# A change to a kernel

A Trainium2 kernel in Tile. Each change is traced through the code before it is run; then its result is given, and at the end why.

## The inputs

From the reference program:

~~~python
D_MODEL = 1024
BATCH = 1
SEQ = 1024
DEPTH = 2
N_A_LAYERS = DEPTH // 2
N_B_LAYERS = DEPTH - N_A_LAYERS
RET_HEADS = 4
RET_QK_DIM = 256
RET_V_DIM = 512
RET_WIDTH = RET_HEADS * RET_V_DIM
RET_QK_WIDTH = RET_HEADS * RET_QK_DIM
RET_CHUNK = 128
ROPE_BASE = 10000.0
SB_HEADS = 8
SB_QK_DIM = 128
SB_V_DIM = 256
SB_QK_WIDTH = SB_HEADS * SB_QK_DIM
SB_WIDTH = SB_HEADS * SB_V_DIM
SB_BLOCK = 128
EPS = 1e-6
kernel_name = "yoco_retention_stickbreaking_hybrid"
_drawn_inputs = setup_inputs
def setup_inputs(seed: int = 0) -> dict:
    key = jax.random.key(seed)
    ks = jax.random.split(key, 12)
    d = D_MODEL
    ret_in_cols = 2 * RET_QK_WIDTH + 2 * RET_WIDTH
    sb_in_cols = SB_QK_WIDTH + SB_WIDTH
    kv_cols = SB_QK_WIDTH + SB_WIDTH
    def gain(k, shape):
        return 1.0 + 0.02 * jax.random.normal(k, shape, jnp.float32)
    def dense(k, shape, fan_in):
        return jax.random.normal(k, shape, jnp.float32) * (fan_in ** -0.5)
    return {
        "x": jax.random.normal(ks[0], (BATCH, SEQ, d), jnp.float32),
        "ret_norm_pre": gain(ks[1], (N_A_LAYERS, d)),
        "ret_w_in": dense(ks[2], (N_A_LAYERS, d, ret_in_cols), d),
        "ret_w_out": dense(ks[3], (N_A_LAYERS, RET_WIDTH, d), RET_WIDTH),
        "ret_norm_post": gain(ks[4], (N_A_LAYERS, d)),
        "kv_norm": gain(ks[5], (d,)),
        "w_kv": dense(ks[6], (d, kv_cols), d),
        "sb_norm_pre": gain(ks[7], (N_B_LAYERS, d)),
        "sb_w_in": dense(ks[8], (N_B_LAYERS, d, sb_in_cols), d),
        "sb_w_out": dense(ks[9], (N_B_LAYERS, SB_WIDTH, d), SB_WIDTH),
        "sb_norm_post": gain(ks[10], (N_B_LAYERS, d)),
    }
def setup_inputs(seed=0):
    import zlib
    import numpy as np
    out = dict(_drawn_inputs(seed))
    spreads = {}
    factors = {'ret_norm_post': 3.309, 'kv_norm': 4.223, 'sb_norm_pre': 4.375, 'sb_norm_post': 5.052}
    for name, (base, spread) in spreads.items():
        noise = np.random.default_rng([zlib.crc32(name.encode()), seed]).standard_normal(out[name].shape)
        drawn = base * np.exp(spread * noise) if base else spread * noise
        out[name] = __import__('jax').numpy.asarray(drawn.astype(out[name].dtype))
    for name, factor in factors.items():
        out[name] = (out[name] * factor).astype(out[name].dtype)
    return out
~~~

## The kernel

This version passes the check below. Parts that the changes do not touch are left out, as marked.

~~~python
import math
from contextlib import ExitStack
import numpy as np
import concourse.bass as bass
import concourse.tile as tile
from concourse import mybir
from concourse._compat import with_exitstack
F32 = mybir.dt.float32
F32R = mybir.dt.float32r
AF = mybir.ActivationFunctionType
ALU = mybir.AluOpType
D = 1024
SEQ = 1024
HT = 512
NH = 4
QK = 256
VD = 512
NPAIR = 4
EPS = 1e-6
GAMMA = [math.exp(math.log1p(-(2.0 ** (-5.0 - h)))) for h in range(NH)]
SKEW = 2
LEAD = 2
QSCALE = 1.0 / math.sqrt(128.0)
G_PRE, G_POST, G_KV, G_SB, G_SBPOST = range(5)
@with_exitstack
def trunk(ctx, tc, xT, wts, gains, trig, ident_in, cols, out):
    nc = tc.nc
    sb = ctx.enter_context(tc.tile_pool(name="sb", bufs=1))
    ps = ctx.enter_context(tc.tile_pool(name="ps", bufs=1, space=bass.MemoryType.PSUM))
    dr = ctx.enter_context(tc.tile_pool(name="dr", bufs=1, space=bass.MemoryType.DRAM))
    BUFS = dict(xh=8, tab=2, wraw=6, whl=3, S=2, qk=1, v=4, vo=4, oT=1, A=5, sgn=2, AT=3,
                ko=2, sg=4, f2=6, acc=2, small=24, col=8, sc0=1, sc1=1, sc2=1, sc3=1, ma=2, mb=2, z=2, o=2)
    cnt = [0]
    def S(tag, shape, dt=F32):
        cnt[0] += 1
        return sb.tile([128] + list(shape), dt, tag=tag, name=f"{tag}{cnt[0]}", bufs=BUFS[tag])
    def PS(tag):
        cnt[0] += 1
        return ps.tile([128, 512], F32, tag=tag, name=f"p{tag}{cnt[0]}", bufs=BUFS[tag])
    def DRAM(name, dt):
        return dr.tile([128, 1024], dt, tag=name, name=name)
    def hl(tag):
        return S(tag, [2, 512], F32R)
    def f32(ap):
        return ap.bitcast(F32)
    def dma(dst, src, eng=nc.sync):
        eng.dma_start(dst.bitcast(F32), src.bitcast(F32))
    keep = tc.keep_in_program_order
    V, A_, G, MM = nc.vector, nc.scalar, nc.gpsimd, nc.tensor.matmul
    gn = sb.tile([128, 48], F32, name="gn")
    dma(gn[:, 0:40], gains)
    cc = sb.tile([128, 32], F32, name="cc")
    mhalf = sb.tile([128, 8], F32, name="mhalf")
    V.memset(mhalf[:], -0.5)
    warm = sb.tile([128, 8], F32, name="warm")
    A_.activation(warm[:], mhalf[:], AF.Sigmoid)
    ident = sb.tile([128, 128], F32, name="ident")
    identr = sb.tile([128, 128], F32R, name="identr")
    onesr = sb.tile([128, 128], F32R, name="onesr")
    ones = sb.tile([128, 128], F32, name="ones")
    V.memset(ones[:], 1.0)
    banks4 = ("ma", "ma", "mb", "mb")
    def late_constants():
        dma(ident[:], ident_in)
        dma(cc[:], cols)
        V.tensor_copy(identr[:], ident[:])
        V.tensor_copy(onesr[:], ones[:])
    def gcol(which, c):
        return gn[:, which * 8 + c:which * 8 + c + 1]
    def unit(idx, gain=None):
        w = S("whl", [2, 1024], F32R)
        for c in range(2):
            o = 512 * c
            raw = S("wraw", [512])
            dma(raw[:], wts[idx, :, o:o + 512])
            for a, b, g in [(p[0] - o, p[1] - o, p[2]) for p in gain if o <= p[0] < o + 512] if gain else [(0, 512, None)]:
                split((w[:, 0, o + a:o + b], w[:, 1, o + a:o + b]), raw[:, a:b], g)
        return w
    def mm3(p, lh, ll, rh, rl, start, stop, goes_on=False):
        kw = dict(skip_group_check=True) if goes_on else {}
        MM(p, lh, rh, start=start, stop=False, **kw)
        MM(p, lh, rl, start=False, stop=False, **kw)
        MM(p, ll, rh, start=False, stop=stop, **kw)
    class Chunks(list):
        def __init__(self, chunks, pre=None):
            super().__init__(chunks)
            self.pre = pre
        def __getitem__(self, i):
            x = super().__getitem__(i)
            return Chunks(x, None if i.start else self.pre) if isinstance(i, slice) else x
        def __add__(self, other):
            turn = self[-2]
            def both():
                other.pre()
                turn()
            return Chunks(list(self)[:-2] + [both, self[-1]] + list(other), self.pre)
    def ahead(n, make):
        box = {}
        def get(u):
            if u < n and u not in box:
                box[u] = make(u)
            return box.get(u)
        return get
    def proj(base, xh, typ, evac, gain=None):
        box = {}
        get = ahead(4, lambda kk: unit(base + kk, gain(kk) if gain else None))
        def chunk(j):
            kk, half, c = j // 4, j // 2 % 2, j % 2
            i = 2 * kk + c
            if j == 0:
                box["b"] = [PS(n) for n in banks4]
            w, x, banks = get(kk), xh[i], box["b"]
            if j % 4 == LEAD:
                get(kk + 1)
            for b in (2 * half, 2 * half + 1):
                bl = slice(128 * b, 128 * b + 128)
                if typ == "N":
                    n = slice(512 * c + 128 * b, 512 * c + 128 * b + 128)
                    mm3(banks[b][:], w[:, 0, n], w[:, 1, n], x[:, 0, :], x[:, 1, :], i == 0, i == 7)
                else:
                    n = slice(512 * c, 512 * c + 512)
                    mm3(banks[b][:], x[:, 0, bl], x[:, 1, bl], w[:, 0, n], w[:, 1, n], i == 0, i == 7)
            if j >= 12 and c:
                evac(2 * half, banks)
        return Chunks([lambda j=j: chunk(j) for j in range(16)], lambda: get(0))
    def outproj(base, oT, y_d, first, acc=None, tags=None):
        box = {}
        get = ahead(4, lambda ng: unit(base + ng))
        def sum_so_far(c):
            y = S("f2", [512])
            if not first:
                dma(y[:], y_d[c])
            return y
        sums = ahead(8, sum_so_far)
        def chunk(j):
            c, half = divmod(j, 2)
            ng, b = divmod(c, 2)
            w = get(ng)
            if j % 4 == LEAD:
                get(ng + 1)
            if half == 0:
                box["p"] = PS(tags[c % 4] if tags and c < 4 else banks4[c % 4])
                sums(c)
                if not first:
                    sums(c + 1)
                    sums(c + 2)
            p, y = box["p"], sums(c)
            for e in (2 * half, 2 * half + 1):
                n = slice(256 * e + 128 * b, 256 * e + 128 * b + 128)
                mm3(p[:], w[:, 0, n], w[:, 1, n], oT()[e][:, 0, :], oT()[e][:, 1, :], e == 0, e == 3)
            if half == 0:
                return
            if first:
                A_.activation(y[:], p[:], AF.Copy)
            else:
                V.tensor_tensor(y[:], p[:], y[:], ALU.add)
            dma(y_d[c], y[:])
            if acc is not None:
                sumsq(acc, y[:], c)
        return Chunks([lambda j=j: chunk(j) for j in range(16)], lambda: get(0))
    def merge(main, *sides, nxt=None):
        done = [0] * len(sides)
        for i, m in enumerate(main):
            if nxt and nxt.pre and i == len(main) - 2:
                nxt.pre()
            m()
            for k, (steps, lead, tail) in enumerate(sides):
                n = len(main) - lead - tail
                upto = min(len(steps), len(steps) * max(0, i + 1 - lead) // n)
                while done[k] < upto:
                    steps[done[k]]()
                    done[k] += 1
    def sumsq(acc, src, c):
        if c == 0:
            acc.append(S("acc", [512]))
            A_.activation(acc[0][:], src, AF.Square)
        else:
            t = S("f2", [512])
            A_.activation(t[:], src, AF.Square)
            G.tensor_tensor(acc[0][:], acc[0][:], t[:], ALU.add)
    def rstd_col(acc):
        p = PS("z")
        for b in range(4):
            MM(p[:, b:b + 1], acc[:, 128 * b:128 * b + 128], ones[:, 0:1], start=True, stop=True)
        ms = S("small", [4])
        V.tensor_scalar(ms[:], p[:, 0:4], 1.0 / D, EPS, ALU.mult, ALU.add)
        col = S("col", [4])
        G.tensor_tensor(col[:], ms[:], mhalf[:, 0:4], ALU.pow)
        return col
    def diag(col):
        d = hl("sgn")
        for b in range(4):
            n = slice(128 * b, 128 * b + 128)
            V.tensor_scalar(d[:, 0, n], ident[:], col[:, b:b + 1], None, ALU.mult)
            V.scalar_tensor_tensor(d[:, 1, n], ident[:], col[:, b:b + 1], f32(d[:, 0, n]), ALU.mult, ALU.subtract)
        return d
    def keep_row(d):
        p = PS("z")
        for l in range(2):
            MM(p[:], onesr[:], d[:, l, :], start=l == 0, stop=l == 1)
        row = S("acc", [512])
        A_.activation(row[:], p[:], AF.Copy)
        return row
    def split(dst, src, scale=None):
        if scale is None:
            A_.activation(dst[0], src, AF.Copy)
            V.tensor_tensor(dst[1], src, f32(dst[0]), ALU.subtract)
        else:
            A_.activation(dst[0], src, AF.Copy, scale=scale)
            V.scalar_tensor_tensor(dst[1], src, scale, f32(dst[0]), ALU.mult, ALU.subtract)
    def flat(x):
        return x[:, :, :].rearrange("p a b -> p (a b)")
    st_d = [[DRAM(f"st{h}{d}", F32R) for d in range(2)] for h in range(NH)]
    y_d = [[dr.tile([128, 512], F32, tag=f"y{t}{c}", name=f"y{t}{c}") for c in range(8)] for t in range(2)]
    h_d = [[DRAM(f"h{t}{c}", F32) for c in range(4)] for t in range(2)]
    k_d = [DRAM(f"k{h}", F32R) for h in range(8)]
    v_d = [[DRAM(f"v{p}{b}", F32R) for b in range(4)] for p in range(NPAIR)]
    class Ctx:
        pass
    xp = xT.rearrange("(c k p) t -> k p c t", c=2, k=4, p=128)
    def a_load(t, i, tag):
        raw = S(tag, [1024])
        dma(raw[:].rearrange("p (c t) -> p c t", c=2), xp[i][:, :, HT * t:HT * t + HT])
        return raw
    def a_prep(t):
        X = Ctx()
        X.xh, X.T, X.raw = [None] * 8, [None] * 4, [None] * 4
        X.cos, X.sin = S("tab", [512]), S("tab", [512])
        def tables():
            dma(X.cos[:], trig[0, :, HT * t:HT * t + HT])
            dma(X.sin[:], trig[1, :, HT * t:HT * t + HT])
        tags = ["A"] * 5 + ["AT"] * 3
        def norm(k):
            i, c = k % 4, k // 4
            if t and c == 0:
                X.raw[i] = a_load(t, i, "S")
                if i == 3:
                    tables()
            src = X.raw[i][:, 512 * c:512 * c + 512]
            V.scalar_tensor_tensor(src, src, gcol(G_PRE, k), X.row[:], ALU.mult, ALU.mult)
            x = X.xh[k] = hl("xh")
            split((x[:, 0, :], x[:, 1, :]), src)
        def sums(i):
            raw = X.raw[i]
            q = [raw[:, 256 * n:256 * n + 256] for n in range(4)]
            X.T[i] = []
            a, b = S("f2", [2, 256]), S("f2", [2, 256])
            V.tensor_tensor(a[:, 0], q[0], q[1], ALU.subtract)
            V.tensor_tensor(a[:, 1], q[2], a[:, 0], ALU.subtract)
            V.tensor_tensor(b[:, 0], q[2], q[0], ALU.subtract)
            V.tensor_tensor(b[:, 1], q[3], a[:, 1], ALU.subtract)
            for f in (a, b):
                x = S(tags.pop(0), [2, 2, 256], F32R)
                split((x[:, :, 0, :], x[:, :, 1, :]), f[:])
                X.T[i] += [x[:, 0], x[:, 1]]
        if t:
            return X, [f for i in range(4) for f in (lambda i=i: norm(i), lambda i=i: norm(4 + i), lambda i=i: sums(i))]
        first = Ctx()
        first.xh = [None] * 8
        def load(k):
            i, c = k % 4, k // 4
# ... lines 262 to 265 left out
            if k == 0:
                first.o = S("oT", [4, 2, 512], F32R)
            if k == 4:
                first.o = S("qk", [4, 2, 512], F32R)
            x = first.xh[k] = first.o[:, k % 4]
            split((x[:, 0, :], x[:, 1, :]), src, gcol(G_PRE, k))
            if k == 0:
                first.acc = S("acc", [512])
                A_.activation(first.acc[:], src, AF.Square)
            else:
                f = S("f2", [512])
                A_.activation(f[:], src, AF.Square)
                V.tensor_tensor(first.acc[:], first.acc[:], f[:], ALU.add)
        def stat1():
            tables()
            first.col = rstd_col(first.acc)
        def stat2():
            first.d = diag(first.col)
        def stat3():
            X.row = keep_row(first.d)
        return X, first, [lambda k=k: load(k) for k in range(8)], \
            [stat1, stat2, stat3] + [lambda k=k: norm(k) for k in range(8)], [lambda i=i: sums(i) for i in range(4)]
    def a_stats(t):
        box = {}
        def sq(i):
            for k in (2 * i - 2, 2 * i - 1):
                if k < 0:
                    continue
                raw = box[k]
                if k == 0:
                    box["acc"] = S("acc", [512])
                    A_.activation(box["acc"][:], raw[:], AF.Square)
                else:
                    A_.activation(raw[:], raw[:], AF.Square)
                    G.tensor_tensor(box["acc"][:], box["acc"][:], raw[:], ALU.add)
            for k in (2 * i, 2 * i + 1):
                if k < 8:
                    raw = box[k] = S("sg", [512])
                    dma(raw[:], xT[128 * k:128 * k + 128, HT * t:HT * t + HT])
        def col():
            box["col"] = rstd_col(box["acc"])
        def dia():
            box["d"] = diag(box["col"])
        def row():
            rowh[0] = keep_row(box["d"])
# ... lines 311 to 321 left out
    class AHead:
        def __init__(self, t, h, X):
            self.t, self.h, self.X, self.base = t, h, X, 16 * h
        def qk(self):
# ... lines 326 to 335 left out
        def vput(self, tb, src, c):
            x = self.v[tb] = hl("v")
            split((x[:, 0, :], x[:, 1, :]), src, c)
        def gput(self, tb, src):
            g = self.sg[tb] = S("sg", [512])
            A_.activation(g[:], src, AF.Sigmoid)
            V.tensor_tensor(g[:], src, g[:], ALU.mult)
        def first_v(self, X):
            self.v = [None] * 4
            def evac(n, bv):
                vc = S("small", [4])
                V.tensor_tensor(vc[:], X.col[:], cc[:, 4 * self.h:4 * self.h + 4], ALU.mult)
                for b in (n, n + 1):
                    self.vput(b, bv[b][:], vc[:, b:b + 1])
            return proj(self.base + 4, X.xh, "V", evac)
        def first_g(self):
            self.sg = [None] * 4
            def evac(n, bg):
                for b in (n, n + 1):
                    self.gput(b, bg[b][:])
            return proj(self.base + 8, self.X.xh, "V", evac)
        def vg(self):
            X, base, h = self.X, self.base, self.h
            self.v, self.sg = [None] * 4, [None] * 4
            box = {"S": [None, None]}
            def left(n, i):
                w = S("whl", [2, 1024], F32R)
                if n == 5:
# ... lines 364 to 366 left out
                    def load(which, kk):
                        raw = S("wraw", [512])
                        dma(raw[:], wts[base + 4 + 4 * which + kk, :, cl])
                        return raw[:]
# ... lines 371 to 390 left out
                return w
            def right(n, kt, tb):
                tl = slice(128 * tb, 128 * tb + 128)
                if n in (1, 2, 3):
                    x, o = X.xh[kt + (0 if n == 1 else 4)], 0 if n == 3 else 256
                    return [x[:, l, o + 128 * tb:o + 128 * tb + 128] for l in range(2)]
                return [X.T[kt][{5: 0, 6: 1, 7: 2, 4: 3}[n]][:, l, tl] for l in range(2)]
            def copy(p):
                c = S("f2", [512])
                A_.activation(c[:], p[:], AF.Copy)
                return c
            def plus(c, p):
                V.tensor_tensor(c[:], p[:], c[:], ALU.add)
                return c[:]
# ... lines 405 to 438 left out
            return Chunks([lambda n=n, i=i, kk=kk: chunk(n, i, kk) for n, i in order for kk in range(2)], lambda: get(0))
        def out(self, y_d, acc=None, tags=None):
            return outproj(self.base + 12, lambda: self.oT, y_d, self.h == 0, acc, tags)
        def scores(self):
# ... lines 443 to 481 left out
            def state_in():
                for d in range(2):
                    s = hl("ko")
                    dma(flat(s), st_d[h][d][:])
                    self.state.append(s)
# ... lines 487 to 508 left out
            def normed():
                ib, p, r, nb = late.pop(0)
                if ib % 2 == 0:
                    self.on2 = S("sgn", [1024])
                on = self.on2[:, 512 * (ib % 2):512 * (ib % 2) + 512]
                A_.activation(on, p[:], AF.Identity, scale=r[:], bias=nb[:])
                self.on.append(on)
# ... lines 516 to 521 left out
        def begin(self):
            steps = self.mix()
            self.left = steps[self.nmix:]
            return steps[:self.nmix]
        def rest(self):
            return self.left if self.nmix else self.mix()
        def tail(self):
            return self.rest() + self.gate(), 1, 4
        def gate(self):
            o = S("qk" if self.h == NH - 1 else "oT", [4, 2, 512], F32R)
            self.oT = [o[:, e] for e in range(4)]
            def step(ib):
                on = self.on[ib]
                V.tensor_tensor(on, on, self.sg[ib][:], ALU.mult)
                pt = PS("z")
                il = slice(128 * ib, 128 * ib + 128)
                for e in range(4):
                    nc.tensor.transpose(pt[:, 128 * e:128 * e + 128], on[:, 128 * e:128 * e + 128], ident[:])
                split((o[:, :, 0, il], o[:, :, 1, il]), pt[:].rearrange("p (e n) -> p e n", e=4))
            return [lambda ib=ib: step(ib) for ib in range(4)]
    def a_post(t, y_d, acc):
        box = {}
        def stat1():
            box["col"] = rstd_col(acc[0])
        def stat2():
            box["d"] = diag(box["col"])
        def row():
            box["rows"] = keep_row(box["d"])
            box["acc"] = S("acc", [512])
        def load(k):
            y, raw = box[k] = pair(k) if t else (S("vo", [512]), S("vo", [512]))
            dma(y[:], y_d[k])
            dma(raw[:], xT[128 * k:128 * k + 128, HT * t:HT * t + HT])
        def add(k):
            c2, c = divmod(k, 2)
            y, raw = box[k]
            V.scalar_tensor_tensor(y[:], y[:], gcol(G_POST, k), box["rows"][:], ALU.mult, ALU.mult)
            (V if t else G).tensor_tensor(y[:], y[:], raw[:], ALU.add)
            dma(h_d[t][c2][:, 512 * c:512 * c + 512], y[:])
        def square(k):
            y, raw = box[k]
            if k == 0:
                A_.activation(box["acc"][:], y[:], AF.Square)
            else:
                A_.activation(raw[:], y[:], AF.Square)
                G.tensor_tensor(box["acc"][:], box["acc"][:], raw[:], ALU.add)
        def stat3():
            colh[t] = rstd_col(box["acc"])
        return [stat1, stat2, row] + in_turn(8, 3 if t else 0, load, add, square) + [stat3]
    def in_turn(n, lead, load, add, square=None):
        def step(k):
            if k == 0:
                for i in range(lead):
# ... lines 575 to 583 left out
    def pair(k):
        if k % 3 == 2:
            return S("tab", [512]), S("tab", [512])
        x = S("S", [2, 512])
        return x[:, 0], x[:, 1]
    def c_prep(t):
        X = Ctx()
        X.xh = [None] * 8
        box = {}
        def load(k):
            c2, c = divmod(k, 2)
            if c == 0:
                raw = box["raw"] = S("A", [2, 512])
                dma(flat(raw), h_d[t][c2][:])
                V.tensor_tensor(raw[:], raw[:], rowh[0][:].unsqueeze(1).broadcast_to([128, 2, 512]), ALU.mult)
            x = X.xh[k] = hl("xh")
            split((x[:, 0, :], x[:, 1, :]), box["raw"][:, c])
        return X, [lambda k=k: load(k) for k in range(8)]
    def c_stats(t):
        box = {}
        def dia():
            box["d"] = diag(colh[t])
        def row():
            rowh[0] = keep_row(box["d"])
        return [dia, row]
    def gkq(kk):
        return [(512 * c + 256 * s, 512 * c + 256 * s + 256, gcol((G_KV, G_SB)[s], 2 * kk + c))
                for c in range(2) for s in range(2)]
    def gone(which):
        return lambda kk: [(512 * c, 512 * c + 512, gcol(which, 2 * kk + c)) for c in range(2)]
    class CPair:
        def __init__(self, t, pr, X):
            self.t, self.pr, self.X, self.base, self.off = t, pr, X, 64 + 16 * pr, HT * t
            self.oT = [None] * 4
            self.A = [[], []]
# ... lines 619 to 632 left out
            def evac(n, bv):
                for b in (n, n + 1):
                    x = S("v", [2, 2, 256], F32R)
                    pv = bv[b][:].rearrange("p (h e) -> p h e", h=2)
                    split((x[:, :, 0, :], x[:, :, 1, :]), pv)
                    self.v.append(x)
                    if self.t == 0:
                        dma(v_d[self.pr][b][:], x[:].rearrange("p h l e -> p (h l e)"))
            return proj(self.base + 4, self.X.xh, "V", evac, gone(G_KV))
        def gproj(self):
            self.sg = []
            def evac(n, bg):
                for b in (n, n + 1):
                    g = S("sg", [512])
                    A_.activation(g[:], bg[b][:], AF.Sigmoid)
                    V.tensor_tensor(g[:], bg[b][:], g[:], ALU.mult)
                    self.sg.append(g)
            return proj(self.base + 8, self.X.xh, "N", evac, gone(G_SB))
        def out(self, y_d, acc=None):
            return outproj(self.base + 12, lambda: self.oT, y_d, self.pr == 0, acc)
        def rows(self, hh):
            box = {}
            def row(tb, part):
# ... lines 656 to 660 left out
                W = off + w
# ... lines 662 to 678 left out
        def tail(self):
            self.gate0()
            st, gate = self.mix(1)
            return st + [gate], 3, 1
        def mix(self, hh):
# ... lines 684 to 686 left out
            box = {}
            def turn(i):
                own, s = blocks[i]
                t0 = s if own else 0
# ... lines 691 to 703 left out
            def mul(i):
# ... lines 705 to 709 left out
                for e in range(2):
                    el = slice(128 * e, 128 * e + 128)
                    mm3(box["po"][e][:, tl], vh[:, el], vl[:, el], at[i][:, 0, tl], at[i][:, 1, tl], i == 0, i == nb - 1)
            def step(i):
                if i < nb:
                    turn(i)
                if i >= SKEW:
                    mul(i - SKEW)
# ... lines 718 to 725 left out
            return [lambda i=i: step(i) for i in range(nb + SKEW)], gate
    def c_post(t, y_d, acc):
        box = {}
        def stat1():
            box["col"] = rstd_col(acc[0])
        def stat2():
            box["d"] = diag(box["col"])
        def row():
            box["rows"] = keep_row(box["d"])
        def load(k):
            c2, c = divmod(k, 2)
            y, raw = box[k] = pair(k)
            dma(y[:], y_d[k])
            dma(raw[:], h_d[t][c2][:, 512 * c:512 * c + 512])
        def add(k):
            y, raw = box[k]
            V.scalar_tensor_tensor(y[:], y[:], gcol(G_SBPOST, k), box["rows"][:], ALU.mult, ALU.mult)
            V.tensor_tensor(y[:], y[:], raw[:], ALU.add)
            dma(out[128 * k:128 * k + 128, HT * t:HT * t + HT], y[:])
        return [stat1, stat2, row] + in_turn(8, 2, load, add)
    def finish(t, P, y_d):
        w = [[None, None] for _ in range(4)]
        hs, y, acc, box = [], [], S("acc", [512]), {}
# ... lines 749 to 757 left out
        def fetch():
            f = S("oT", [8, 512])
            for c in range(8):
                dma(f[:, c], y_d[c])
                y.append(f[:, c])
# ... lines 763 to 788 left out
        def row(th):
            box["row"] = PS("z")
            MM(box["row"][:, :256], ones[:], box["d"][:, :256], start=True, stop=True)
        def write(th, k):
            tl = slice(256 * th, 256 * th + 256)
            h = hs[k // 2][:, 512 * (k % 2) + 256 * th:512 * (k % 2) + 256 * th + 256]
            V.scalar_tensor_tensor(y[k][:, tl], y[k][:, tl], gcol(G_SBPOST, k), box["row"][:, :256], ALU.mult, ALU.mult)
            (G if th == 0 or k in (0, 2, 4) else V).tensor_tensor(y[k][:, tl], y[k][:, tl], h, ALU.add)
            dma(out[128 * k:128 * k + 128, HT * t + 256 * th:HT * t + 256 * th + 256], y[k][:, tl])
        def post(th):
            return [lambda: col(th), lambda: row(th)] + [lambda k=k: write(th, k) for k in range(8)]
# ... lines 800 to 802 left out
    def run():
        phases = [("A", 0), ("A", 1), ("C", 0), ("C", 1)]
        X, first, load, norm, sums = a_prep(0)
        post, pend = [], []
        def go(main, sides=None):
            if pend:
                m, s = pend.pop()
                merge(m, *(s() if s else []), nxt=main)
            if main is not None:
                pend.append((main, sides))
        for ip, (kind, t) in enumerate(phases):
            yd, last = y_d[ip % 2], None
            nxt = phases[ip + 1] if ip + 1 < len(phases) else None
            n0, n1, n2 = 4, 5, 2
            post3 = [post[:n0], post[n0:n0 + n1], post[n0 + n1:n0 + n1 + n2], post[n0 + n1 + n2:]]
# ... lines 818 to 820 left out
            for u in range(4):
                if kind == "A":
                    H = AHead(t, u, X)
                    if u == 0 and ip == 0:
                        main = H.first_v(first)
                        load[0]()
                        for k in range(8):
# ... lines 828 to 833 left out
                            if k > 2:
                                norm[k - 3]()
                        go(H.qk(), lambda: [(norm[5:], 0, 4)])
                        go(H.first_g(), lambda H=H: [(H.scores(), 6, 0), (sums, 0, 6)])
                        H.nmix = 0
                        last = H
                        continue
                    elif u == 0:
                        go(H.qk())
                    else:
                        n = 7 if ip == 0 and u == 1 else 8
                        go(H.qk(), lambda L=last, n=n: [(L.rest(), 0, n), (L.gate(), 18 - n, 2)])
                        held = last.out(yd, None, None if u < 3 else ("ma",) * 4)
                        go(held if u < 3 else held[:4],
                           lambda H=H, L=last, u=u, side=(pre if u == 2 and nxt[0] == "A" else post[:5] if u == 1 else post[7:10] if u == 2 else pre, 0, 2 if u < 3 else 0):
                           [(L.give, 0, 12 if u < 3 else 0), side, (H.scores(), 5, 1) if u < 3 else ([], 0, 0)])
                        held = held[4:]
                    H.nmix = 3 if t else 2
                    go(H.vg(), lambda H=H, u=u, more=post[5:7] if u == 1 else post[10:] if u == 2 else []:
                       [([], 0, 0) if 0 < u < 3 else (H.scores(), 3, 15), (H.begin(), 20, 0), (more, 4, 8)])
                    last = H
                else:
                    P = CPair(t, u, X)
                    if u == 0:
                        go(P.kqproj())
                        go(P.vproj(), lambda P=P: [(P.rows(0), 2, 0), (post3[0], 5, 0)])
                    else:
                        def ends(L=last, more=post3[2] if u == 1 else []):
                            L.gate0()
                            st, gate = L.mix(1)
                            return [(st + [gate], 6, 2), (more, 0, 4)]
                        go(P.kqproj(), ends)
                        held = last.out(yd)
                        if u < 3:
                            go(held + P.vproj(), lambda P=P, more=(post3[3], 4, 0) if u == 1 else (pre, 8, 8): [(P.rows(0), 4, 8), more])
                        else:
                            go(P.vproj(), lambda P=P: [(P.rows(0), 4, 4)])
                    def weigh(P=P, u=u):
                        st, gate = P.mix(0)
                        P.gate0 = gate
                        return [(st + P.rows(1), 5 if u == 0 else 0, 0), (post3[1] if u == 0 else [], 2, 0)]
                    go(P.gproj(), weigh)
                    last = P
            acc = []
            if nxt:
                go(held, lambda L=last: [L.tail(), (load[:n], 0, 0)])
                X, load = (a_prep if nxt[0] == "A" else c_prep)(nxt[1])
                X.row = rowh[0]
                n = len(load) // 2
                go(last.out(yd, acc), lambda L=last, load=load, n=n: [(L.give if kind == "A" else [], 0, 12), (load[n:], 0, 4)])
                post = (a_post if kind == "A" else c_post)(t, yd, acc)
            else:
                go(None)
                prep, fetch, (first, second), post = finish(t, last, yd)
                merge(held, last.tail(), (prep, 0, 0))
                fetch()
                merge(first)
                merge(second, (post(0), 1, 1))
                for s in post(1):
                    s()
    with tc.manual_schedule(engines={mybir.EngineType.DVE}):
        run()
def _shape_constants():
    half = QK // 2
    inv = (np.float32(1.0) / (np.float32(10000.0) ** (np.arange(half, dtype=np.float32) / np.float32(half)))).astype(np.float32)
    ang = (np.arange(SEQ, dtype=np.float32)[None, :] * inv[:, None]).astype(np.float32)
    trig = np.stack([np.cos(ang.astype(np.float64)), np.sin(ang.astype(np.float64))]).astype(np.float32)
    cols = np.zeros((128, 32), np.float64)
    p = np.arange(128, dtype=np.float64)
    for h in range(NH):
        for b in range(4):
            lg = math.log1p(-(2.0 ** (-5.0 - h)))
            t = 128 * b + p
            cols[:, 4 * h + b] = np.exp(-lg * t)
            cols[:, 16 + 4 * h + b] = EPS * 256.0 * np.exp(-2.0 * lg * t)
    return trig, np.eye(128, dtype=np.float32), cols.astype(np.float32)
def _in_units(w):
    return w.reshape(4, 2, 128, 512).transpose(0, 2, 1, 3).reshape(4, 128, 1024)
def _out_units(w):
    return w.reshape(4, 128, 4, 256).transpose(2, 1, 0, 3).reshape(4, 128, 1024)
def kernel(x, ret_norm_pre, ret_w_in, ret_w_out, ret_norm_post, kv_norm, w_kv,
           sb_norm_pre, sb_w_in, sb_w_out, sb_norm_post):
    import concourse.bacc as bacc
    from concourse.bass_utils import run_bass_kernel_spmd
    x = np.asarray(x)
    wi, wo = np.asarray(ret_w_in)[0], np.asarray(ret_w_out)[0]
    wk, si, so = np.asarray(w_kv), np.asarray(sb_w_in)[0], np.asarray(sb_w_out)[0]
    units = []
    for h in range(NH):
        a, b = 256 * h, 512 * h
        units += [_in_units(np.concatenate([wi[:, a:a + 256], wi[:, 1024 + a:1280 + a]], axis=1)),
                  _in_units(wi[:, 2048 + b:2560 + b]), _in_units(wi[:, 4096 + b:4608 + b]),
                  _out_units(wo[b:b + 512])]
    for p in range(NPAIR):
        a, b = 256 * p, 512 * p
        units += [_in_units(np.concatenate([wk[:, a:a + 256], si[:, a:a + 256]], axis=1)),
                  _in_units(wk[:, 1024 + b:1536 + b]), _in_units(si[:, 1024 + b:1536 + b]),
                  _out_units(so[b:b + 512])]
    gains = np.stack([np.asarray(g).reshape(8, 128) for g in
                      (ret_norm_pre, ret_norm_post, kv_norm, sb_norm_pre, sb_norm_post)])
    trig, ident, cols = _shape_constants()
    ins = {
        "xT": np.ascontiguousarray(x[0].T),
        "wts": np.ascontiguousarray(np.concatenate(units)),
        "gains": np.ascontiguousarray(gains.transpose(2, 0, 1).reshape(128, 40)),
        "trig": trig,
        "ident": ident,
        "cols": cols,
    }
    nc = bacc.Bacc("TRN2", target_bir_lowering=False, num_devices=1, dynamic_dma_scratch_size=1024)
    arrays, args = {}, []
    for name, a in ins.items():
        arrays[f"in_{name}_dram"] = a
        args.append(nc.dram_tensor(f"in_{name}_dram", a.shape, mybir.dt.from_np(a.dtype), kind="ExternalInput").ap())
    args.append(nc.dram_tensor("out_0_dram", (D, SEQ), F32, kind="ExternalOutput").ap())
    with tile.TileContext(nc) as tc:
        trunk(tc, *args)
    r = run_bass_kernel_spmd(nc, [arrays], core_ids=[0])
    return np.ascontiguousarray(r.results[0]["out_0_dram"].T)[None]
~~~

## The check

Each version is built for the chip and then run in the instruction-level simulator with its race detector on. The run must end, and the outputs must be finite and agree with the reference within bounds. A version can fail by a data race, a semaphore race, a deadlock, NaN or inf, wrong values, a read of memory that it has not written, or a refusal by the build. The simulator fills memory that was never written with NaN and refuses most reads of bytes that still belong to an earlier tile. Tile gives a tile its slot at its first write; tiles of one tag take their slots in the order in which the code first writes them, while other ready work may be reordered; a deadlock over slots is found when the kernel is built.

## Change 1, to the kernel above

~~~diff
--- before.py
+++ after.py
@@ -22,9 +22,374 @@
 LEAD = 2
 QSCALE = 1.0 / math.sqrt(128.0)
 G_PRE, G_POST, G_KV, G_SB, G_SBPOST = range(5)
+PEE, ACTE, DVEE, POOLE, SPE = range(5)
+ENGINES = ("tensor", "scalar", "vector", "gpsimd", "sync")
+LAG = {(PEE, ACTE): 37, (PEE, DVEE): 38, (PEE, SPE): 31, (PEE, POOLE): 60,
+       (ACTE, PEE): 53, (ACTE, DVEE): 33, (ACTE, POOLE): 68, (ACTE, SPE): 26,
+       (DVEE, PEE): 55, (DVEE, ACTE): 34, (DVEE, POOLE): 79, (DVEE, SPE): 28,
+       (POOLE, PEE): 55, (POOLE, ACTE): 33, (POOLE, DVEE): 34, (POOLE, SPE): 27,
+       (SPE, PEE): 40, (SPE, ACTE): 23, (SPE, DVEE): 24, (SPE, POOLE): 73}
+OVERLAP = (0, 100, 80, 45, 0)
+DMA_SPARE = 300.0
+class Tile:
+    def __init__(self, pool, shape, dt, name, tag=None, bufs=None, psum=False, dram=False):
+        self.pool, self.shape, self.dt, self.name, self.tag, self.bufs = pool, list(shape), dt, name, tag, bufs
+        self.psum, self.dram = psum, dram
+        self.real, self.log, self.users, self.left = None, [], 0, 0
+        self.at = None
+        n = math.prod(self.shape[1:])
+        self.grain = 64 if n > 64 else 1
+        self.view = View(self, (), np.arange(n, dtype=np.int32).reshape([1] + self.shape[1:]))
+    def ap(self):
+        if self.real is None:
+            kw = dict(tag=self.tag, bufs=self.bufs) if self.bufs else {}
+            self.real = self.pool.tile(self.shape, self.dt, name=self.name, **kw)
+        return self.real
+class View:
+    def __init__(self, tile, chain, cells):
+        self.tile, self.chain, self.cells = tile, chain, cells
+    def _to(self, step, cells):
+        return View(self.tile, self.chain + (step,), cells)
+    def __getitem__(self, k):
+        ks = k if isinstance(k, tuple) else (k,)
+        return self._to(("__getitem__", (k,), {}), self.cells[(slice(None),) + ks[1:]])
+    def bitcast(self, dt):
+        return self._to(("bitcast", (dt,), {}), self.cells)
+    def unsqueeze(self, n):
+        return self._to(("unsqueeze", (n,), {}), np.expand_dims(self.cells, n))
+    def broadcast_to(self, shape):
+        return self._to(("broadcast_to", (shape,), {}), self.cells)
+    def rearrange(self, how, **kw):
+        left, right = how.split("->")
+        a, b = _groups(left), _groups(right)
+        sizes = dict(kw)
+        x = self.cells
+        for g, n in zip(a, x.shape):
+            known = math.prod(sizes[v] for v in g if v in sizes and v != "p")
+            free = [v for v in g if v not in sizes]
+            if free:
+                sizes[free[0]] = n // known
+        names = [v for g in a for v in g]
+        x = x.reshape([sizes[v] for v in names])
+        x = x.transpose([names.index(v) for g in b for v in g])
+        x = x.reshape([math.prod(sizes[v] for v in g) for g in b])
+        return self._to(("rearrange", (how,), kw), x)
+    def mask(self):
+        t = self.tile
+        if t.psum:
+            return 1
+        m = 0
+        for c in np.unique(self.cells // t.grain):
+            m |= 1 << int(c)
+        return m
+    def size(self):
+        return self.cells.size
+    def ap(self):
+        x = self.tile.ap()
+        for name, a, kw in self.chain:
+            x = x[a[0]] if name == "__getitem__" else getattr(x, name)(*a, **kw)
+        return x
+def _groups(t):
+    out, inner = [], None
+    for w in t.replace("(", " ( ").replace(")", " ) ").split():
+        if w == "(":
+            inner = []
+        elif w == ")":
+            out.append(inner)
+            inner = None
+        elif inner is not None:
+            inner.append(w)
+        else:
+            out.append([w])
+    return out
+def _real(x):
+    return x.ap() if isinstance(x, View) else x
+class Op:
+    pass
+class Recorder:
+    def __init__(self, nc):
+        self.nc, self.ops, self.last_weights = nc, [], None
+        for e, name in enumerate(ENGINES):
+            setattr(self, name, Engine(self, e, name))
+    def tile(self, pool, shape, dt, name, **kw):
+        return Tile(pool, shape, dt, name, **kw).view
+    def add(self, engine, method, args, kw):
+        o = Op()
+        o.i, o.engine, o.method, o.args, o.kw = len(self.ops), engine, method, args, kw
+        views = [x for x in list(args) + list(kw.values()) if isinstance(x, View)]
+        out = args[0]
+        o.deps, o.tiles = set(), []
+        for x in views:
+            if x.tile not in o.tiles:
+                o.tiles.append(x.tile)
+        for x in views:
+            t, m, w = x.tile, x.mask(), x is out
+            for j, jm, jw in t.log:
+                if jm & m and (w or jw):
+                    o.deps.add(j)
+        for x in views:
+            t, m, w = x.tile, x.mask(), x is out
+            if w:
+                t.log = [(j, jm & ~m, jw) for j, jm, jw in t.log if jm & ~m]
+            t.log.append((o.i, m, w))
+        o.deps.discard(o.i)
+        self.cost(o, out, [x for x in views if x is not out])
+        for t in o.tiles:
+            t.users += 1
+        self.ops.append(o)
+    def cost(self, o, out, ins):
+        e, m, kw = o.engine, o.method, o.kw
+        n = out.size() if isinstance(out, View) else ins[0].size()
+        psum = any(x.tile.psum for x in ins)
+        small = sum(1 for x in ins[1:] if x.size() <= 4 < n)
+        o.port, o.step = False, 0
+        if e == SPE:
+            o.bytes, o.store = n * 512, not isinstance(out, View) or out.tile.dram
+            o.took = 385
+            return
+        if e == PEE:
+            fp = ins[0].tile.dt == F32 and m == "transpose"
+            w = (id(ins[0].tile), ins[0].chain) if m == "matmul" else (id(ins[0].tile), 0)
+            key = (ins[0].tile.name, int(ins[0].cells.flat[0]))
+            new, self.last_weights = key != self.last_weights, key
+            if m == "transpose":
+                pace = 109 if fp else 62
+            elif ins[0].tile.dt == F32:
+                pace = 224 if n == 1 else 1.6 * n
+            else:
+                pace = n * 0.4434 if n >= 256 else max(n * 0.4434, 112 if new else 57)
+            o.step, o.took = pace, pace + 162
+            return
+        if e == ACTE:
+            base = 171 + 0.833 * n if psum else 212 + 0.805 * n
+            o.took = base + (80 if small == 1 else 180 if small else 0)
+        elif e == DVEE:
+            if m == "tensor_tensor_scan":
+                o.took, o.port = 225 + 2.0 * n, True
+            elif m in ("tensor_tensor", "scalar_tensor_tensor"):
+                two = sum(1 for x in ins if x.size() > 4) > 1
+                o.port = two and not psum
+                o.took = (208 if m[0] == "s" and not psum else 147) + 1.046 * n
+            elif m == "bn_stats":
+                o.took = 692
+            else:
+                o.took = 140 + 1.05 * n
+        else:
+            o.port = True
+            if m == "affine_select":
+                o.took = 180 + 0.89 * n
+            elif kw.get("op") == ALU.pow or ALU.pow in o.args:
+                o.took = 390 + 160 * n
+            else:
+                o.took = 186 + 2.16 * n
+        o.step = o.took - OVERLAP[e]
+    def emit(self, order):
+        for o in order:
+            f = getattr(getattr(self.nc, ENGINES[o.engine]), o.method)
+            f(*[_real(a) for a in o.args], **{k: _real(v) for k, v in o.kw.items()})
+class Engine:
+    def __init__(self, rec, e, name):
+        self._rec, self._e, self._name = rec, e, name
+    def __getattr__(self, method):
+        return lambda *a, **kw: self._rec.add(self._e, method, a, kw)
+def in_turn_of_buffers(ops):
+    left, users = {}, {}
+    for o in ops:
+        for t in o.tiles:
+            users[t] = users.get(t, 0) + 1
+    live, placed, put, waiting = {}, [None] * len(ops), [], []
+    def fits(o):
+        if any(placed[j] is None for j in o.deps):
+            return False
+        return all(t in left or not t.bufs or live.get(t.tag, 0) < t.bufs for t in o.tiles)
+    def place(o):
+        placed[o.i] = len(put)
+        put.append(o)
+        for t in o.tiles:
+            if t.bufs:
+                if t not in left:
+                    left[t] = users[t]
+                    live[t.tag] = live.get(t.tag, 0) + 1
+                left[t] -= 1
+                if not left[t]:
+                    live[t.tag] -= 1
+    for o in ops:
+        waiting.append(o)
+        k = 0
+        while k < len(waiting):
+            if fits(waiting[k]):
+                place(waiting.pop(k))
+                k = 0
+            else:
+                k += 1
+    assert not waiting
+    for k, o in enumerate(put):
+        o.deps = {placed[j] for j in o.deps}
+    for k, o in enumerate(put):
+        o.i = k
+    return put
+class Plan:
+    def __init__(self, ops):
+        self.ops = ops
+        n = len(ops)
+        self.succ = [[] for _ in ops]
+        for o in ops:
+            for j in o.deps:
+                self.succ[j].append(o.i)
+        users, self.turn = {}, {}
+        for o in ops:
+            o.gets, o.puts = [], []
+            for t in o.tiles:
+                if t.bufs:
+                    if t not in users:
+                        users[t] = []
+                        o.gets.append(t)
+                        self.turn.setdefault(t.tag, []).append(t)
+                    users[t].append(o.i)
+        self.users = users
+        self.reuse = [[] for _ in ops]
+        for seq in self.turn.values():
+            for k in range(seq[0].bufs, len(seq)):
+                first = users[seq[k]][0]
+                ends = sorted((users[t] for t in seq[:k]), key=lambda u: u[-1])
+                for j in ends[k - seq[0].bufs]:
+                    if j < first:
+                        self.reuse[j].append(first)
+    def limits(self, when, end):
+        late = [0.0] * len(self.ops)
+        for o in reversed(self.ops):
+            x = when[o.i] if o.engine == PEE else end
+            took = 2800 if o.engine == SPE else o.took
+            for j in self.succ[o.i]:
+                x = min(x, late[j] - took - 40)
+            for j in self.reuse[o.i]:
+                x = min(x, late[j] - took - 40)
+            late[o.i] = x
+        return late
+    def run(self, late, look=True):
+        ops = self.ops
+        n = len(ops)
+        need = [len(o.deps) for o in ops]
+        ready = [0.0] * n
+        end = [0.0] * n
+        start = [0.0] * n
+        waiting = [[] for _ in ENGINES]
+        pe = [o.i for o in ops if o.engine == PEE]
+        at_pe = 0
+        free = [0.0] * 5
+        port = {DVEE: 0.0, POOLE: 0.0}
+        server = 0.0
+        slots = {tag: [0.0] * seq[0].bufs for tag, seq in self.turn.items()}
+        next_turn = {tag: 0 for tag in self.turn}
+        left = {t: len(u) for t, u in self.users.items()}
+        last = dict.fromkeys(self.users, 0.0)
+        for o in ops:
+            if not need[o.i] and o.engine != PEE:
+                waiting[o.engine].append(o.i)
+        order = []
+        def possible(i):
+            o = ops[i]
+            r = ready[i]
+            for t in o.gets:
+                s = slots[t.tag]
+                if not s or self.turn[t.tag][next_turn[t.tag]] is not t:
+                    return None
+                m = min(s) + 35
+                if m > r:
+                    r = m
+            return r
+        def best(e):
+            if e == PEE:
+                if at_pe == len(pe) or need[pe[at_pe]]:
+                    return None
+                r = possible(pe[at_pe])
+                return None if r is None else (max(r, free[e]), pe[at_pe])
+            c = []
+            for i in waiting[e]:
+                r = possible(i)
+                if r is not None:
+                    c.append((max(r, free[e]), late[i], i))
+            if not c:
+                return None
+            t0 = min(c)[0]
+            t, l, i = min((x for x in c if x[0] <= t0 + 30), key=lambda x: (x[1], x[2]))
+            if look:
+                step = 385 if e == SPE else ops[i].step
+                for x in c:
+                    if t < x[0] < t + step and x[1] < l and x[1] < t + step:
+                        if l > x[0] + (385 if e == SPE else ops[x[2]].step):
+                            t, l, i = x
+                            step = 385 if e == SPE else ops[i].step
+            return t, i
+        while len(order) < n:
+            pick = None
+            for e in range(5):
+                b = best(e)
+                if b and (pick is None or b < pick):
+                    pick = b
+            assert pick, "nothing can go on"
+            t, i = pick
+            o = ops[i]
+            e = o.engine
+            if e == SPE:
+                server = max(t + 1200, server) + o.bytes / 300.0
+                end[i] = server + (217 if o.store else 717) + DMA_SPARE
+                free[e] = t + 385
+            else:
+                took = o.took
+                if o.port:
+                    other = POOLE if e == DVEE else DVEE
+                    if port[other] > t:
+                        took += port[other] - t
+                    port[e] = t + took - 60
+                end[i] = t + took
+                free[e] = t + (o.step if e == PEE else took - OVERLAP[e])
+            start[i] = t
+            order.append(i)
+            if e == PEE:
+                at_pe += 1
+            else:
+                waiting[e].remove(i)
+            for tl in o.gets:
+                s = slots[tl.tag]
+                s.remove(min(s))
+                next_turn[tl.tag] += 1
+            for tl in o.tiles:
+                if tl.bufs:
+                    left[tl] -= 1
+                    last[tl] = max(last[tl], end[i])
+                    if not left[tl]:
+                        slots[tl.tag].append(last[tl])
+            for j in self.succ[i]:
+                need[j] -= 1
+                f = ops[j].engine
+                ready[j] = max(ready[j], end[i] + LAG[e, f] if e != f else free[e] if e == PEE else end[i] + 20)
+                if not need[j] and ops[j].engine != PEE:
+                    waiting[ops[j].engine].append(j)
+        return order, start, end
+    def best(self, rounds=3):
+        ops = self.ops
+        when, t = [0.0] * len(ops), 6000.0
+        for o in ops:
+            if o.engine == PEE:
+                when[o.i] = t
+                t += o.step
+        found = None
+        for _ in range(rounds):
+            late = self.limits(when, t + 9000.0)
+            order, start, end = self.run(late)
+            if found is None or max(end) < found[0]:
+                found = (max(end), [ops[i] for i in order], start)
+            for o in ops:
+                if o.engine == PEE:
+                    when[o.i] = start[o.i]
+                    t = start[o.i]
+            print('sched', max(end), 'last pe', t)
+        return found
 @with_exitstack
 def trunk(ctx, tc, xT, wts, gains, trig, ident_in, cols, out):
-    nc = tc.nc
+    rec = Recorder(tc.nc)
+    nc = rec
     sb = ctx.enter_context(tc.tile_pool(name="sb", bufs=1))
     ps = ctx.enter_context(tc.tile_pool(name="ps", bufs=1, space=bass.MemoryType.PSUM))
     dr = ctx.enter_context(tc.tile_pool(name="dr", bufs=1, space=bass.MemoryType.DRAM))
@@ -33,31 +398,30 @@
     cnt = [0]
     def S(tag, shape, dt=F32):
         cnt[0] += 1
-        return sb.tile([128] + list(shape), dt, tag=tag, name=f"{tag}{cnt[0]}", bufs=BUFS[tag])
+        return rec.tile(sb, [128] + list(shape), dt, f"{tag}{cnt[0]}", tag=tag, bufs=BUFS[tag])
     def PS(tag):
         cnt[0] += 1
-        return ps.tile([128, 512], F32, tag=tag, name=f"p{tag}{cnt[0]}", bufs=BUFS[tag])
+        return rec.tile(ps, [128, 512], F32, f"p{tag}{cnt[0]}", tag=tag, bufs=BUFS[tag], psum=True)
     def DRAM(name, dt):
-        return dr.tile([128, 1024], dt, tag=name, name=name)
+        return rec.tile(dr, [128, 1024], dt, name, dram=True)
     def hl(tag):
         return S(tag, [2, 512], F32R)
     def f32(ap):
         return ap.bitcast(F32)
     def dma(dst, src, eng=nc.sync):
         eng.dma_start(dst.bitcast(F32), src.bitcast(F32))
-    keep = tc.keep_in_program_order
     V, A_, G, MM = nc.vector, nc.scalar, nc.gpsimd, nc.tensor.matmul
-    gn = sb.tile([128, 48], F32, name="gn")
+    gn = rec.tile(sb, [128, 48], F32, "gn")
     dma(gn[:, 0:40], gains)
-    cc = sb.tile([128, 32], F32, name="cc")
-    mhalf = sb.tile([128, 8], F32, name="mhalf")
+    cc = rec.tile(sb, [128, 32], F32, "cc")
+    mhalf = rec.tile(sb, [128, 8], F32, "mhalf")
     V.memset(mhalf[:], -0.5)
-    warm = sb.tile([128, 8], F32, name="warm")
+    warm = rec.tile(sb, [128, 8], F32, "warm")
     A_.activation(warm[:], mhalf[:], AF.Sigmoid)
-    ident = sb.tile([128, 128], F32, name="ident")
-    identr = sb.tile([128, 128], F32R, name="identr")
-    onesr = sb.tile([128, 128], F32R, name="onesr")
-    ones = sb.tile([128, 128], F32, name="ones")
+    ident = rec.tile(sb, [128, 128], F32, "ident")
+    identr = rec.tile(sb, [128, 128], F32R, "identr")
+    onesr = rec.tile(sb, [128, 128], F32R, "onesr")
+    ones = rec.tile(sb, [128, 128], F32, "ones")
     V.memset(ones[:], 1.0)
     banks4 = ("ma", "ma", "mb", "mb")
     def late_constants():
@@ -211,7 +575,7 @@
     def flat(x):
         return x[:, :, :].rearrange("p a b -> p (a b)")
     st_d = [[DRAM(f"st{h}{d}", F32R) for d in range(2)] for h in range(NH)]
-    y_d = [[dr.tile([128, 512], F32, tag=f"y{t}{c}", name=f"y{t}{c}") for c in range(8)] for t in range(2)]
+    y_d = [[rec.tile(dr, [128, 512], F32, f"y{t}{c}", dram=True) for c in range(8)] for t in range(2)]
     h_d = [[DRAM(f"h{t}{c}", F32) for c in range(4)] for t in range(2)]
     k_d = [DRAM(f"k{h}", F32R) for h in range(8)]
     v_d = [[DRAM(f"v{p}{b}", F32R) for b in range(4)] for p in range(NPAIR)]
@@ -891,8 +1255,10 @@
                 merge(second, (post(0), 1, 1))
                 for s in post(1):
                     s()
-    with tc.manual_schedule(engines={mybir.EngineType.DVE}):
-        run()
+    run()
+    end, order, start = Plan(in_turn_of_buffers(rec.ops)).best()
+    with tc.manual_schedule():
+        rec.emit(order)
 def _shape_constants():
     half = QK // 2
     inv = (np.float32(1.0) / (np.float32(10000.0) ** (np.arange(half, dtype=np.float32) / np.float32(half)))).astype(np.float32)
~~~

### Trace

1. The diff, hunk by hunk.
- Hunk 1 adds host-side classes: `Tile` and `View` (lazy tiles, cell masks), `Recorder` (records ops, builds `deps`), `in_turn_of_buffers`, and `Plan` (list scheduler). No instruction is added.
- Hunk 2 sets `nc = rec`, so every `nc.<engine>.<method>` call is recorded.
- Hunk 3 makes `S`, `PS`, `DRAM` and the constants lazy. `BUFS`, shapes and tags stay, except that `DRAM` loses `tag=name`. The name `keep` is deleted.
- Hunk 4 makes `y_d` lazy, also without a tag.
- Hunk 5 runs `run()` as a recording, reorders the ops, and emits them under `tc.manual_schedule()` with no engine set.

2. Is the deleted `keep` still used? No printed line uses it. A use in a left-out part would raise a NameError, and the diff edits none of those parts. Those lines of `finish`, `mix`, `rows`, `score`, `scores`, `state_out`, `turn`, `rope`, `left` and `chunk` are left out, so no finding rests on them.

3. Do untagged DRAM tiles share a slot? `Tile.ap` has `kw = dict(tag=self.tag, bufs=self.bufs) if self.bufs else {}`, and then `self.pool.tile(self.shape, self.dt, name=self.name, **kw)`. All are created on one line with distinct names: `st00`…`st31`, `y00`…`y17`, `h00`…`h13`, `k0`…`k7`, `v00`…`v33`. The constants `gn`, `cc`, `ident` were already created with `name=` only in a `bufs=1` pool and live together, which fits the name separating slots there, though their variables have the same names. For these constants, a shared slot with `bufs=1` would deadlock. The distinct `name=self.name` argument is what speaks against it.

4. Are the masks in `add` sound? `cells` has shape `[1] + shape[1:]`, and `__getitem__` drops the partition index: `self.cells[(slice(None),) + ks[1:]]`.
- `gn`: n = 48, grain 1. The load sets bits 0..39; `gcol(G_SBPOST, 7)` reads bit 39. Covered.
- `whl` [2,1024]: grain 64. `w[:, 0, o+a:o+b]` with `gkq` bounds 0, 256, 512, 768 gives bits 0–3, 4–7, and so on. Aligned.
- `o[:, :, 0, il]` on [4,2,512], ib = 3: cells 1024e + 384..511, bits 16e+6 and 16e+7. Aligned.
- The pruning `t.log = [(j, jm & ~m, jw) ...]` is exact when writes cover whole grains. When two writes share a grain, the second depends on the first through `jm & m and (w or jw)`, so the chain still holds.

5. PSUM. `mask` returns 1 for a PSUM tile, so each write depends on every earlier access and each read on the last write. In `rstd_col` the four `MM(p[:, b:b+1], ..., start=True, stop=True)` chain, and the `tensor_scalar` depends on b = 3. `Plan.run` issues PE ops strictly by `pe[at_pe]`. Could `in_turn_of_buffers` break an accumulation group? A delayed matmul delays all later ops on its tile through `any(placed[j] is None for j in o.deps)`. Two reads of one bank, as in `split` or `gput`, are linked through `dst[0]` or `g`; where they are not, Tile serializes a same-bank pair of two engines. No conflict follows.

6. `rearrange` run by hand.
- `flat`: "p a b -> p (a b)" on cells (1,2,512) gives p = 1, a = 2, b = 512, result (1,1024).
- "p (c t) -> p c t", c = 2: known 2, t = 1024 // 2 = 512.
- "p (e n) -> p e n", e = 4: n = 128.
- "p h l e -> p (h l e)": 2·2·256 = 1024.
All shapes agree.

7. In-place ops. `w = x is out` is an identity test. `V.tensor_tensor(y[:], p[:], y[:], ALU.add)` builds two Views of `y`: one write, one read, with no self-dependency, since `t.log` is scanned before `o.i` is appended to it. In `norm`, `src, src` is one object, counted twice as a write, which is the stricter case. In `dma`, `dst.bitcast(F32)` is `args[0]`. For the final store `args[0]` is a real AP, so the only View is a read, and `cost` takes `ins[0].size()`. These hold.

8. Are there writes or state that `add` cannot see? Only `args[0]` is a write. A second output passed by keyword would be logged as a read, and a consumer that depends only on it could be emitted ahead of its producer, reading unwritten or older bytes. No printed call has a second output. `cost` names `bn_stats`, `tensor_tensor_scan` and `affine_select`, each timed with one `out`. The Trainium skill, "DVE: scalar operands, raw-bit mode, write accounting and state across instructions", warns that flops outliving an instruction do not show in access patterns. The removed `keep` points at such a concern, but the deciding lines are left out.

9. Does a View escape `_real`? `emit` converts top-level args and keyword values: `scale=r[:]`, `bias=nb[:]`, and scalars such as `col[:, b:b+1]` are covered. The first chain step may be an integer index on the real tile (`x[:, 0]` in `pair`), as before. `flat` starts with `x[:, :, :]`. Every other printed View operand begins with an index, except `y_d[c]`, where `bitcast` acts on the tile directly, as before.

10. Can slots deadlock? `fits` admits a new tile only when `live.get(t.tag, 0) < t.bufs`, and a slot returns at the tile's last user. In `Plan.run`, `possible` demands a free entry in `slots[t.tag]` and that the tile is `self.turn[t.tag][next_turn[t.tag]]`.
- For `sc0`, bufs 1: tile 2 waits until `left[tile 1]` is 0.
- For `wraw`, bufs 6: the seventh load waits on a finished `split`.
So in the emitted order every first write comes after all users of the slot's earlier tile. With each engine following that one global order, every wait points backwards and no cycle forms.

11. Can the planner stall on `assert pick`? The `put` order is feasible. With first use in turn, the earliest unplaced op in `put` has its deps done, is next on PE if a PE op, and is next in its tag's turn. Tiles earlier in the turn that had finished in `put` have finished here, so a slot is free. An op getting two tiles of one tag cannot occur, since an input was written earlier. `assert not waiting`: the greedy pass defers only ops that lack a slot or depend on a deferred op. The printed case is `a_prep(1)`, where `X.cos, X.sin` of tag `tab` are first written late in `tables()`; turn follows first use, so it fits. In `reuse`, `ends[k - bufs]` has k entries and index ≥ 0.

12. Space and legality. Tags, shapes and `bufs` are unchanged; PSUM stays 4·1 + 2 + 2 + 2 + 2 = 12 tags' slots on paper, which exceeds 8 banks. Resolved: `sc0..sc3` are either SBUF tags or alternatives, and ma, mb, z, o give 2+2+2+2 = 8 banks exactly. This corrects step 10 only in that `sc0` is an SBUF tag. Unused tiles are now never created, which only shrinks space. No operand changes engine or memory.

13. Semaphores. None were written by hand; Tile derives all waits from the emitted accesses, DRAM tiles included. Stores to `out` cover disjoint ranges and have no reader.

14. Weighing. The emitted order respects every read and write dependency in the printed lines and every slot limit, so values match the earlier version. No certain fault is found. Possible ones, ranked: a build refusal or slot deadlock under the all-engine `manual_schedule()`, then a hidden second output giving a stale read. The riskiest new access is a first write into a reused slot, closed by `if not s or self.turn[t.tag][next_turn[t.tag]] is not t`. The forecast is a pass.

Verdict before the run: it passes the check (chance of passing: 62 in 100).

### Result

The version deadlocked.

~~~text
DeadlockException: Deadlock detected!
Tile S1561_141 (needed by I-142, InstDMACopy from kernel.py::189) is waiting for a slot of tag 'S' of pool 'sb' (bufs=2); all of that tag's slots are held by S13_81, S3_77.
If the tiles on a line above must be live at the same time, raise bufs= for their tag or give some of them another tag.
  line 1315, in kernel: with tile.TileContext(nc) as tc:
~~~

## Trying a fix

The message says that I-142, a DMA, needs S1561_141 while S3_77 and S13_81 hold both slots of tag `S`. `Plan` puts a tile into `o.gets` only for its first user in its input order, and `possible` tests slots and turn only over `o.gets`. A later user need not depend on that first one. In `a_post(1)`, `pair` puts `y` and `raw` in one `S` tile: the load of `y` depends on `y_d`, the load of `raw` from `xT` on nothing. The planner can therefore emit `raw` at the start, unchecked; S1561 is likely such a tile. The line at fault is `o.gets.append(t)`, standing alone. `unit`, `diag` and `fetch` also write parts of a tile independently. Each later user must follow the slot's claimant; an edge in `Plan` mends all of them.

~~~diff
--- before.py
+++ after.py
@@ -246,4 +246,7 @@
                         o.gets.append(t)
                         self.turn.setdefault(t.tag, []).append(t)
+                    elif users[t][0] not in o.deps:
+                        o.deps.add(users[t][0])
+                        self.succ[users[t][0]].append(o.i)
                     users[t].append(o.i)
         self.users = users
~~~

Every later user now counts the claiming op in `need`, so nothing touches a tile before its slot and turn are checked. Each new edge points backwards in the feasible `put` order, so it adds no cycle and no planner stall, and `need` and `succ` stay matched. No tile, slot or byte is added. The remaining risk is a fault that the early deadlock hid, such as an unseen second output in left-out lines or a real slot wait. A pass is expected. Chance of passing: 80 in 100.

The patched version passed the check.

The pass confirms that the deadlock is gone; the patched version was not run on a chip. It does not confirm that S1561 comes from `pair`, which the try called likely. The patch cures the fault for the check but adds more order than the slot needs: in the plan the `raw` load waits for the `y` load, whichever could come first. That gives up an early `raw` load. The edge covers `unit`, `diag` and `fetch` too, untested alone.

## Why change 1 failed

The deciding rule is Tile's: a tile takes its slot at its first write, and first writes within a tag keep the order of the code. Before the change that code order put the first write of each `pair` tile after those of the earlier `S` tiles, so neither half could overtake them. The change makes the planner's emission the code order, and so makes that protection only as good as its own slot test.

On a chip. The build stops while the instructions are being ordered, so no program exists and nothing reaches a chip.

The trace in hindsight. Step 10 went wrong: "So in the emitted order every first write comes after all users of the slot's earlier tile." It assumed that the op carrying `o.gets` is also the first one emitted on its tile. Its examples, `wraw` and `sc0`, never tried a tile with two independent writers. Step 4 saw disjoint writes in `whl` and `o`, but asked only whether the masks are sound, not which write takes the slot, and step 9 passed `x[:, 0]` in `pair` for its index alone. Computing the masks of `x[:, 0], x[:, 1]` (bits 0–7 and 8–15) and the empty `deps` of the `xT` load in `a_post` would have shown an ungated write.

Step 14 ranked a build refusal or slot deadlock first, then offered as the closing guard the `self.turn[t.tag][next_turn[t.tag]] is not t` line, which an op with empty `o.gets` never reaches. Its claim that the emitted order respects "every slot limit" was therefore false, as was step 10's "every wait points backwards and no cycle forms". Step 12's "`sc0` is an SBUF tag" has no printed support, nor has counting `o` as PSUM: the printed `PS` calls name only ma, mb and z, which take 6 banks. The hidden second output that step 8 held possible caused no failure in the check: the patched version leaves `add` unchanged and passes.

To carry over. When a change reorders instructions with its own slot model, find every tile whose disjoint parts are written by separate instructions, and check that each such write is gated on the slot, above all a load from an input that has no dependencies.
